# A change to a kernel

A Trainium2 kernel in raw Bass. Each change is traced through the code before it is run; then its result is given, and at the end why.

## The inputs

From the reference program:

~~~python
D_MODEL = 1024
BATCH = 1
SEQ = 512
DEPTH = 2
GRID_W = 64
CTX_LEN = 256
EPS = 1e-6
F32 = jnp.float32
HEAD_DIM = 64
GROUP_W = D_MODEL // 2
D_FF = 256 * ((8 * D_MODEL // 3 + 255) // 256)
N_MOD = 9
NA_HEADS = GROUP_W // HEAD_DIM
NA_WIN_R = 8
NA_WIN_C = 16
NA_QBLK = 16
NA_STRIP = NA_QBLK + NA_WIN_C
SSD_HEADS = GROUP_W // HEAD_DIM
SSD_P = HEAD_DIM
SSD_GROUPS = 2
SSD_STATE = 128
SSD_CONV = 4
SSD_CHUNK = 128
SSD_CONV_CH = GROUP_W + 2 * SSD_GROUPS * SSD_STATE
LRU_W = GROUP_W
LRU_BLOCKS = LRU_W // HEAD_DIM
LRU_BS = LRU_W // LRU_BLOCKS
LRU_CONV = 4
LRU_C = 8.0
DIFF_HEADS = GROUP_W // (2 * HEAD_DIM)
DIFF_QBLK = 128
ROPE_BASE = 10000.0
AB_SPLITS = (GROUP_W, GROUP_W, GROUP_W, GROUP_W, SSD_CONV_CH, 2 * SSD_HEADS)
AB_IN = sum(AB_SPLITS)
CD_SPLITS = (LRU_W, LRU_W, GROUP_W, GROUP_W, GROUP_W)
CD_IN = sum(CD_SPLITS)
kernel_name = 'hybrid_na_ssd_rglru_diffattn_prefix_dit'
~~~

The reference program's inputs, by name, type and shape:

~~~text
x: float32 [1, 512, 1024]
c: float32 [1, 1024]
ctx: float32 [1, 256, 1024]
c_ctx: float32 [1024]
w_mod: float32 [2, 1024, 9216]
b_mod: float32 [2, 9216]
norm_g: float32 [2, 3, 1024]
ffn_w1: float32 [2, 2, 1024, 2816]
ffn_w3: float32 [2, 2, 1024, 2816]
ffn_w2: float32 [2, 2, 2816, 1024]
ab_w_in: float32 [1, 1024, 3088]
ab_w_out: float32 [1, 1024, 1024]
na_q_g: float32 [1, 64]
na_k_g: float32 [1, 64]
na_rpb: float32 [1, 8, 15, 31]
ssd_conv_w: float32 [1, 4, 1024]
ssd_conv_b: float32 [1, 1024]
ssd_dt_bias: float32 [1, 2, 8]
ssd_a_log: float32 [1, 2, 8]
ssd_d: float32 [1, 8]
ssd_norm_g: float32 [1, 512]
cd_w_in: float32 [1, 1024, 2560]
cd_w_out: float32 [1, 1024, 1024]
lru_conv_w: float32 [1, 4, 512]
lru_conv_b: float32 [1, 512]
lru_wa: float32 [1, 2, 8, 64, 64]
lru_ba: float32 [1, 2, 512]
lru_wx: float32 [1, 2, 8, 64, 64]
lru_bx: float32 [1, 2, 512]
lru_lambda: float32 [1, 2, 512]
diff_q_g: float32 [1, 64]
diff_k_g: float32 [1, 64]
diff_lambda: float32 [1, 4, 64]
diff_subln_g: float32 [1, 128]
~~~

## The kernel

This version passes the check below. Parts that the changes do not touch are left out, as marked.

~~~python
from contextlib import ExitStack
import numpy as np
import concourse.bass as bass
import concourse.mybir as mybir
from concourse.alu_op_type import AluOpType as ALU
F32 = mybir.dt.float32
F32R = mybir.dt.float32r
ACT = mybir.ActivationFunctionType
AX = mybir.AxisListType
P = 128
D = 1024
NLAT, NCTX = 512, 256
T = NLAT + NCTX
# ... lines 14 to 20 left out
NT = T // P
TX = T + 16
# ... lines 23 to 60 left out
def build(nc, dr):
    ctx = ExitStack()
    with ctx:
        arena0 = 2048
        def at(name, shape, word, dt=F32):
            return nc.alloc_sbuf_tensor_at(name, shape, dt, offset=arena0 + 4 * word)
# ... lines 67 to 69 left out
        xh, uxh = at("xh", [P, KC, T], w, F32R), at("uxh", [P, KC, TX], w, F32R); w += KC * TX
        XL = w
        xl, uxl = at("xl", [P, KC, T], w, F32R), at("uxl", [P, KC, TX], w, F32R); w += KC * TX
# ... lines 73 to 80 left out
        TB = w
# ... lines 82 to 85 left out
        SQ = w
# ... lines 87 to 91 left out
        M = at("M", [P, 2 * NMT, 2], w); w += 4 * NMT
# ... lines 93 to 96 left out
        eps = at("eps", [P, 1], w); w += 8
# ... lines 98 to 101 left out
        def cst(n):
            return con[:, CCOL[n][0]:CCOL[n][1]]
# ... lines 104 to 120 left out
        pad = [at(f"pad{s}", [P, 774], TB + s * 776) for s in range(2)]
        cb = [at(f"cb{s}", [P, 771], TB + (2 + s) * 776) for s in range(2)]
        sqh, sql = at("sqh", [P, T], TB + 2 * 776, F32R), at("sql", [P, T], TB + 3 * 776, F32R)
        vsa = at("vsa", [P, 6, 512], XH + 4 * TX)
        vsb = at("vsb", [P, 4, 512], XL + 4 * TX)
# ... lines 126 to 128 left out
        nsT += [at(f"nsT{s + 2}", [P, 512], TB + 1792 + s * 512) for s in range(2)]
        rb = at("rb", [P, 8, RPB_RUN], SQ)
        bm = [at(f"bm{s}", [P, 512], TB + s * 512) for s in range(2)]
        namask = at("namask", [P, 3, 256], TB + 1024)
        vst = [at(f"vst{s}", [P, 512], ABX + s * 512) for s in range(2)]
        nst = at("nst", [P, 4, 8], TB + 2816)
# ... lines 135 to 138 left out
        hsa = at("hsa", [P, 6, 512], XH + 4 * TX)
        hsb = at("hsb", [P, 4, 512], XL + 4 * TX)
        hst = [[hsa[:, s, :] for s in range(5)], [hsa[:, 5, :]] + [hsb[:, s, :] for s in range(4)]]
        gy = at("gy", [P, 4, T], VT0)
        SET = (TB, SQ)
# ... lines 144 to 148 left out
        lng, rsg = at("lng", [P, T], TB), at("rsg", [P, T], TB + T)
        vg = [at(f"vg{s}", [P, T], TB + (2 + s) * T) for s in range(2)]
        w = H
        k2 = at("k2", [P, 4, T], w); w += 4 * T
        q2 = at("q2", [P, 4, NLAT], w); w += 4 * NLAT
# ... lines 154 to 158 left out
        hsum, hsuml = at("hsum", [P, 4, NLAT], w), at("hsuml", [P, 4, NLAT], w, F32R)
        xpad = [at(f"xpad{s}", [P, 774], w + s * 776) for s in range(2)] + pad; w += 4 * NLAT
        rope = at("rope", [P, 2, NLAT], w); w += 2 * NLAT
        t2b = at("t2b", [P, NLAT], w); w += NLAT
        assert w <= MR + 3 * D
# ... lines 164 to 174 stand in the diff
            for s_ in shape[1:]:
                n *= s_
            t_ = at(name, shape, fw[0], dt)
            fw[0] += (n + 7) // 8 * 8
            assert fw[0] <= LIMIT, (name, fw[0], LIMIT)
            return t_
        assert FREE <= LIMIT
        wdt, wdh, wdl = small("wdt", [P, P]), small("wdh", [P, P], F32R), small("wdl", [P, P], F32R)
# ... lines 183 to 191 stand in the diff
        par_landed, con_landed, x_landed, out_stored = sem("par_landed"), sem("con_landed"), sem("x_landed"), sem("out_stored")
        raw_landed = [sem("raw_landed0"), sem("raw_landed1")]
        hi_done, lo_done, mm_done = sem("hi_done"), sem("lo_done"), sem("mm_done")
        psum_free = [sem("psum_free0"), sem("psum_free1")]
        h_hi, h_ready = sem("h_hi"), sem("h_ready")
        mini_landed = [sem(f"mini_landed{q}") for q in range(len(MINI_GROUPS))]
        gmini_landed = sem("gmini_landed")
        mini_mm, mini_dot = sem("mini_mm"), sem("mini_dot")
        mod_landed = [sem(f"mod_landed{j}") for j in range(3)]
        mod_dot, mod_prod, mod_sum = sem("mod_dot"), sem("mod_prod"), sem("mod_sum")
        scb0_landed, scb0_ready, scb_landed, scb_ready = (sem("scb0_landed"), sem("scb0_ready"), sem("scb_landed"),
                                                          sem("scb_ready"))
        sc_ready, eps_set, prep_done = sem("sc_ready"), sem("eps_set"), sem("prep_done")
        sq_done, ssq_acc, norm_sum, act_chain, rstd_ready = (sem("sq_done"), sem("ssq_acc"), sem("norm_sum"),
                                                             sem("act_chain"), sem("rstd_ready"))
        u_scaled, u_hi, u_ready, u_read, u_gate = (sem(n) for n in ("u_scaled", "u_hi", "u_ready", "u_read", "u_gate"))
        v_ready, xn_hi, xn_ready, pad_set = sem("v_ready"), sem("xn_hi"), sem("xn_ready"), sem("pad_set")
        fw[0] = FREE
        t1b = [small(f"t1b{s}", [P, NLAT]) for s in range(2)]
        junk = small("junk", [P, P])
        coef = small("coef", [P, 8, 8])
        dl = small("dl", [P, 8])
        dg = small("dg", [P, 4])
        st2 = small("st2", [P, 4, 8])
        hsq, hrs = small("hsq", [P, 3, 16]), small("hrs", [P, 16])
        qg2 = small("qg2", [P, 2])
        fw[0] = FREE
        onq = [at(f"onq{s}", [P, 512], SQ + 2048 + 512 * s) for s in range(2)]
        onq += [small(f"onq{s + 2}", [P, 512]) for s in range(2)]
        wdt_landed, wdt_hi, wdt_lo, dt_mm, dt_copied, dt_turned, dt_abs, dt_exp, dt_set, dve_chain = (
            sem(n) for n in ("wdt_landed", "wdt_hi", "wdt_lo", "dt_mm", "dt_copied", "dt_turned", "dt_abs", "dt_exp", "dt_set", "dve_chain"))
        sql_set, kq_sq, kq_sum, kq_ln, kq_rs, kq_done = (sem(n) for n in ("sql_set", "kq_sq", "kq_sum", "kq_ln", "kq_rs", "kq_done"))
        pad_zero, conv_tap, conv_done, cv_ready = (sem(n) for n in ("pad_zero", "conv_tap", "conv_done", "cv_ready"))
        rb_landed, mask_landed, bm_zero, bm_ready = (sem(n) for n in ("rb_landed", "mask_landed", "bm_zero", "bm_ready"))
        vst_ready = sem("vst_ready")
        vt_done, vs_ready, s_done, nmax_ready, p_ready, pn_ready, tr_done, pt_ready, pv_done, inv_ready = (
            sem(n) for n in ("vt_done", "vs_ready", "s_done", "nmax_ready", "p_ready", "pn_ready", "tr_done", "pt_ready",
                             "pv_done", "inv_ready"))
        cat_hi, na_cat = sem("cat_hi"), sem("na_cat")
        tk_done, tk_ready, acs_mm, tm_set, dend_set, dw_set, xw_ready, st_mm, hm_set, h_set = (
            sem(n) for n in ("tk_done", "tk_ready", "acs_mm", "tm_set", "dend_set", "dw_set", "xw_ready",
                             "st_mm", "hm_set", "h_set"))
        r_mm, d_ready, l_ready, e_ready, m_ready, xdt_ready, y_mm, y_read, gz_done = (
            sem(n) for n in ("r_mm", "d_ready", "l_ready", "e_ready", "m_ready", "xdt_ready", "y_mm", "y_read", "gz_done"))
        cb_set, gsq_done, gn_sum, gn_rs, vg_ready, gcat_hi, ssd_cat = (
            sem(n) for n in ("cb_set", "gsq_done", "gn_sum", "gn_rs", "vg_ready", "gcat_hi", "ssd_cat"))
# ... lines 238 to 248 stand in the diff
        SUM_AT = {(10, 3): 0, (12, 2): 1, (13, 4): 2, (14, 4): 3, (15, 2): 4, (16, 2): 5, (17, 2): 6, (18, 2): 7}
        SWAP_AT = {(13, 5): 0, (14, 5): 1, (15, 6): 2, (16, 4): 3, (17, 1): 4, (18, 0): 5, (19, 0): 6, (19, 6): 7}
        TURN_AT = {(19, 2): 0, (19, 5): 1}
        AB = BASE["ab_in"]
        ABO = BASE["ab_out"]
        NU = 40
        NPR = NU // 2
# ... lines 256 to 276 left out
        def from_banks(buf, a, b):
            banks = buf[:].rearrange("p (h q) -> p h q", h=2)[:, :, 0:T // 2]
            return banks.rearrange("p h (j t) -> p j h t", t=P)[:, a // (2 * P):b // (2 * P)]
        block = ctx.enter_context(nc.Block())
# ... lines 281 to 349 left out
        def _(pe):
# ... lines 351 to 493 left out
            def na_pe():
# ... lines 495 to 508 left out
                def scores(p):
                    if 1 <= p < 17:
                        pe.wait_ge(nmax_ready, 2 * p)
                    if p >= 17:
                        pe.wait_ge(p_ready, 2 * p)
                    heads_ = []
                    for u in (2 * p, 2 * p + 1):
                        h = u % 8
                        hp = slice(64 * (h % 2), 64 * (h % 2) + 64)
                        heads_.append((G[0][:, 512 * (u % 2):512 * (u % 2) + 512], kq[hp, h // 2, :], kq[hp, 4 + h // 2, :]))
                    if p < 16:
                        n = p // 4
                        for bank, kk, qq in heads_:
                            pe.matmul(bank[:, 0:256].rearrange("p (r c) -> p r c", c=32), qq[:, P * n:P * n + P],
                                      strip(kk[:, 0:NLAT], 8, 32, STRIP0[n]), start=True, stop=True)
                        for bank, kk, qq in heads_:
                            pe.matmul(bank[:, 256:512], qq[:, P * n:P * n + P], kk[:, NLAT:T], start=True, stop=True
                                      ).then_inc(s_done, 1)
                    else:
                        for w_ in range(2):
                            for bank, kk, qq in heads_:
                                mm = pe.matmul(bank[:, 256 * w_:256 * w_ + 256], qq[:, NLAT + P * w_:NLAT + P * w_ + P],
                                               kk[:, NLAT:T], start=True, stop=True)
                                if w_ == 1:
                                    mm.then_inc(s_done, 1)
# ... lines 534 to 541 left out
                def values(p):
                    pe.wait_ge(pt_ready, 2 * p + 2)
                    if p >= 2:
                        pe.wait_ge(na_cat, p - 1)
                    for c in range(4):
                        for u in (2 * p, 2 * p + 1):
                            h = u % 8
                            o = NP[64 * (h % 2):64 * (h % 2) + 64, 512 * (p % 2):512 * (p % 2) + 256]
                            if p < 16:
                                g, w_, first, last = (2 * (p // 4) + c if c < 2 else 6 + c), 0, c == 0, c == 3
                            else:
                                g, w_, first, last = 8 + c % 2, c // 2, c % 2 == 0, c % 2 == 1
                            mm = pe.matmul(o[:, P * w_:P * w_ + P], vtile(g)[:, 64 * h:64 * h + 64],
                                           nsT[u % 4][:, P * c:P * c + P], start=first, stop=last)
                    mm.then_inc(pv_done, 1)
# ... lines 557 to 565 left out
            def ssd_pe():
# ... lines 567 to 598 left out
                def prep_y(u):
                    tt, g, st = u // 2, u % 2, u % 2
# ... lines 601 to 618 left out
                def y(u):
                    tt, g, st = u // 2, u % 2, u % 2
# ... lines 621 to 680 left out
            def head_sum(i):
# ... lines 682 to 685 left out
                if i < 4:
                    pe.wait_ge(sql_set, 8 + i + 1)
                    for a, e, _s in SEGS:
                        pe.matmul(NP[:, a:e], blkr[:], sqh[:, a:e], start=True, stop=False)
                        mm = pe.matmul(NP[:, a:e], blkr[:], sql[:, a:e], start=False, stop=True)
                else:
                    pe.wait_ge(kq_sq, 16 + 4 + i + 1)
                    mm = pe.matmul(NP[:, 0:NLAT], cst("blk"), sq[i % 2][:, 0:NLAT], start=True, stop=True)
                mm.then_inc(kq_sum, 1)
            def swap(i):
# ... lines 696 to 700 left out
                src = k2[:, i, 0:NLAT] if i < 4 else q2[:, i - 4, :]
                pe.matmul((B6, B7)[i % 2], cst("swap"), src, start=True, stop=True).then_inc(rope_mm, 1)
            def turn_v(q):
                pe.wait_ge(psum_free[q % 2], (CD + 16 + q) // 2 + 1)
                if q == 0:
                    pe.wait_ge(kq_ln, 16)
                elif q < 3:
                    pe.wait_ge(v2_ready, q)
                else:
                    pe.wait_ge(t2_set, 8)
                for tt in range(NT):
                    mm = pe.transpose((NP, NP, NP, B67)[q][:, P * tt:P * tt + P], vT2[:, q, P * tt:P * tt + P], cst("ident"))
                mm.then_inc(v2_done, 1)
            def cd_in_pe():
                gemm_unnormed(CD, 4, SEGS)
                gemm_staggered(CD + 2, SEGS, 4)
                for c in range(4, CD_IN_T):
                    def under(k):
                        if c in GATES_IN and k in (2, 6):
                            gates(GATES_IN[c], k // 4)
                        if (c, k) in SUM_AT:
                            head_sum(SUM_AT[c, k])
                        if (c, k) in SWAP_AT:
                            swap(SWAP_AT[c, k])
                        if (c, k) in TURN_AT:
# ... lines 726 to 793 stand in the diff
                        if k == KC - 1:
                            mm.then_inc(mm_done, 1)
                for c in range(2, CD_OUT_T):
                    weights_ready(CDO + c, c % 2, (CDO + c) // 2)
# ... lines 798 to 824 left out
        def out_bank(p):
            if p < 16:
                return NP[:, 512 * (p % 2):512 * (p % 2) + P].rearrange("p (r w) -> p r w", w=16)
            return NP[:, 512 * (p % 2):512 * (p % 2) + NCTX]
        @block.scalar
        def _(act):
            chained = [0]
            def chain(ins):
                chained[0] += 1
                ins.then_inc(act_chain, 1)
                act.wait_ge(act_chain, chained[0])
            def split_hi(t, slot, n, nk):
# ... lines 837 to 839 left out
                act.activation(wh[slot][:, 0:nk * P], raw[slot][:, 0:nk * P], ACT.Copy).then_inc(hi_done, 1)
# ... lines 841 to 848 left out
            def sum_mod(it, j, more):
                act.wait_ge(mod_prod, it * 3 + (j + 1))
                act.activation(mraw[:, j, :], mraw[:, j, :], ACT.Copy,
                               accum_out=M[:, bass.ds(it * 3 + (24 + j), 1), 1:2].rearrange("p a s -> p (a s)")
# ... lines 853 to 859 left out
            def up(b, hb, look, mods, ns, unnormed_first):
                def pair(i, nk, late=None, late_more=True, now=None, more=True):
                    split_hi(i * 2 + (b + 2), 0, i + (b // 2 + 1), nk)
                    act.wait_ge(mm_done, i * 2 + (b + 1))
                    if not (isinstance(i, int) and i == 0 and b == 0):
                        act.wait_ge(psum_free[1], i + b // 2)
                    up_out, up_in = (by_block(g1s[:, 0:T]), from_banks(G[0], 0, T)) if ns == T else (g1s[:, 0:ns], G[0][:, 0:ns])
                    act.activation(up_out, up_in, ACT.Silu).then_inc(psum_free[0], 1)
# ... lines 868 to 977 left out
            def ab_in_act():
# ... lines 979 to 987 left out
                def silu_conv(i):
                    act.wait_ge(conv_done, i + 1)
                    for a, e, o in ((0, NLAT, 0), (NLAT, T, 3)):
                        ins = act.activation(cv[:, i, a:e], cb[i % 2][:, a + o:e + o], ACT.Silu,
                                             bias=pr("scb")[:, i:i + 1])
# ... lines 993 to 1034 left out
            def na_act():
# ... lines 1036 to 1038 left out
                def expo(u):
# ... lines 1040 to 1042 left out
                    st = nst[:, u % 4, :]
# ... lines 1044 to 1068 left out
            def ssd_act():
# ... lines 1070 to 1076 left out
                for u in range(12):
                    st = u % 2
# ... lines 1079 to 1097 left out
            def cd_in_act():
# ... lines 1099 to 1106 left out
                def add_bias(i):
                    act.wait_ge(conv_done, 8 + i + 1)
                    for a, e, o in ((0, NLAT, 0), (NLAT, T, 3)):
                        ins = act.activation(xc[:, i, a:e], cb[i % 2][:, a + o:e + o], ACT.Identity,
                                             bias=pr("lcb")[:, i:i + 1])
# ... lines 1112 to 1132 left out
                def gates(p_):
                    for d in range(2):
                        for g, (dst, bias) in enumerate(((lR, "lba"), (lI, "lbx"))):
# ... lines 1136 to 1138 left out
                            act.activation(dst[d][:], (NP, B67)[g][:, 0:T], ACT.Sigmoid,
                                           bias=pr(bias)[:, 4 * d + p_:4 * d + p_ + 1]).then_inc(gate_sig, 1)
                    for d in range(2):
                        e = 4 * d + p_
                        act.wait_ge(gate_sig, 4 * p_ + 2 * d + 1)
                        act.activation(lA[d][:], lR[d][:], ACT.Exp, scale=coef[:, 6, e:e + 1]).then_inc(lru_a, 1)
                        act.wait_ge(lru_a, 2 * p_ + d + 1)
                        act.activation(lR[d][:], lR[d][:], ACT.Tanh, scale=coef[:, 7, e:e + 1]).then_inc(lru_t, 1)
# ... lines 1147 to 1150 left out
                def hi(p_):
                    act.wait_ge(lru_o, p_ + 1)
                    act.activation(gateh[:, p_, :], hsum[:, p_, :], ACT.Copy).then_inc(lru_hi, 1)
                act.wait_ge(xn_ready, 40)
                act.wait_ge(coef_set, 1)
                for c in range(2, CD_IN_T):
# ... lines 1157 to 1171 left out
                    if c == 6:
                        gates(1)
                        hi(0)
                    if c == 7:
                        root(1)
                    if c == 8:
# ... lines 1178 to 1180 left out
                        hi(1)
# ... lines 1182 to 1186 left out
                    if c == 10:
                        gates(3)
                        squares(2)
                        hi(2)
# ... lines 1191 to 1194 left out
                    if c == 12:
# ... lines 1196 to 1198 left out
                        hi(3)
# ... lines 1200 to 1204 left out
                        copy_v(0)
                        copy_v(1)
            def copy_v(q):
                act.wait_ge(v2_done, q + 1)
                act.activation(vtok[:, :, P * q:P * q + P],
# ... lines 1210 to 1246 stand in the diff
            act.activation(sc[:].rearrange("p k s -> p (k s)"), pr("cc"), ACT.Silu).then_inc(sc_ready, 1)
            act.wait_ge(x_landed, 16)
            for j in range(KC):
                square(j, 0, x[:, j, :], T)
            split_hi(0, 0, 0, KC)
# ... lines 1252 to 1270 left out
            down(CDO, KC, KC, 5, NLAT)
# ... lines 1272 to 1274 left out
        def _(dve):
            chained = [0]
            def chain(ins):
                chained[0] += 1
                ins.then_inc(dve_chain, 1)
                dve.wait_ge(dve_chain, chained[0])
            def split_lo(t, slot, nk):
                dve.wait_ge(hi_done, t + 1)
                dve.tensor_tensor(wl[slot][:, 0:nk * P], raw[slot][:, 0:nk * P],
                                  wh[slot][:, 0:nk * P].bitcast(F32), ALU.subtract).then_inc(lo_done, 1)
            def dot(tile, s, scv, out):
                return dve.scalar_tensor_tensor(B67[:], tile, 1.0, scv[:, s, :], ALU.mult, ALU.mult, accum_out=out)
# ... lines 1287 to 1298 left out
            def up(b, hb, look, mods, ns, unnormed_first):
                first = int(unnormed_first)
                def pair(i, nk):
# ... lines 1302 to 1306 left out
                    dve.wait_ge(psum_free[0], i + (b // 2 + 1))
                    if not (isinstance(i, int) and i == 0 and hb == 0):
                        dve.wait_ge(h_ready, i + hb)
                    if ns == T:
                        dve.tensor_tensor(by_block(hf[:, 0:T]), by_block(g1s[:, 0:T]), from_banks(G[1], 0, T), ALU.mult
                                          ).then_inc(psum_free[1], 1)
                    else:
                        dve.tensor_tensor(hf[:, 0:ns], g1s[:, 0:ns], G[1][:, 0:ns], ALU.mult).then_inc(psum_free[1], 1)
# ... lines 1315 to 1333 left out
            def scale_bank(s, n, ns, out):
                dve.wait_ge(mm_done, FIRST_TILE[n] + s + 1)
                dve.tensor_copy(pb[:, s, :], G[s][:, T:T + 2])
                for src, a, b in late_tokens(G[s], ns):
                    ins = dve.tensor_tensor(out[:, a:b], src, rstd[:, a:b], ALU.mult)
# ... lines 1339 to 1345 left out
            def hidden(n, segs):
                dve.wait_ge(psum_free[1], FIRST_TILE[n] // 2 + 1)
                dve.wait_ge(psum_free[0], FIRST_TILE[n] // 2 + 1)
                for a, b, c in segs:
                    ins = dve.scalar_tensor_tensor(hfu[:, a:b], hfu[:, a:b], pb[:, 1, c:c + 1], g1u[:, a:b], ALU.add, ALU.mult)
# ... lines 1351 to 1358 left out
            def down(d, look, same, n, segs, nn=None):
                for i in range(DOWN // 2):
                    for s in range(2):
# ... lines 1362 to 1364 left out
                        for a, b, c in segs:
# ... lines 1366 to 1370 left out
                            elif segs is SEGS:
                                xv = by_block(x[:, j, a:b])[:, 0]
                                ins = dve.scalar_tensor_tensor(xv, from_banks(G[s], a, b)[:, 0], modG[:, n, j, c:c + 1], xv,
                                                               ALU.mult, ALU.add)
                            else:
                                ins = dve.scalar_tensor_tensor(x[:, j, a:b], G[s][:, a:b], modG[:, n, j, c:c + 1],
# ... lines 1377 to 1428 left out
            def norm(n, segs, between):
                ns = segs[-1][1]
                c0 = (n // 3) * NMT + 3 * KC * (n % 3)
                def rest(j):
                    dve.wait_ge(v_ready, 8 * n + j + 1)
                    dve.wait_ge(xn_hi, 8 * n + j + 1)
                    for a, b, c in segs:
                        ins = dve.scalar_tensor_tensor(xl[:, j, a:b], vn[j % 4][:, a:b], M[:, c0 + j, c:c + 1],
                                                       xh[:, j, a:b].bitcast(F32), ALU.add, ALU.subtract)
                    ins.then_inc(xn_ready, 1)
                def scaled(j):
                    if j >= 4:
                        dve.wait_ge(xn_ready, 8 * n + j - 3)
                    for a, b, c in segs:
                        ins = dve.scalar_tensor_tensor(vn[j % 4][:, a:b], x[:, j, a:b], modA[:, n, j, c:c + 1], rstd[:, a:b],
# ... lines 1444 to 1482 left out
            def ab_in_dve():
# ... lines 1484 to 1490 left out
                def conv(i):
# ... lines 1492 to 1496 left out
                    for k in range(4):
# ... lines 1498 to 1500 left out
                        else:
                            ins = dve.scalar_tensor_tensor(dst[:], src[:, k:k + 771], tap, dst[:], ALU.mult, ALU.add)
# ... lines 1503 to 1506 left out
                for c in range(2, AB_IN_T):
# ... lines 1508 to 1534 left out
                    if c == 12:
                        dve.wait_ge(dt_turned, 1)
                        bias = pr("dtb").unsqueeze(1).to_broadcast([P, NT, 16])
# ... lines 1538 to 1549 left out
            def na_dve():
# ... lines 1551 to 1560 left out
                def biased_max(u):
                    dve.wait_ge(s_done, u + 1)
                    st, bank = nst[:, u % 4, :], G[0][:, 512 * (u % 2):512 * (u % 2) + 512]
# ... lines 1564 to 1574 left out
                def normalise(u):
                    st = nst[:, u % 4, :]
# ... lines 1577 to 1584 left out
                def out_lo(p):
                    dve.wait_ge(cat_hi, p + 1)
                    dve.tensor_tensor(cat_view(xl, p), out_bank(p), cat_view(xh, p).bitcast(F32), ALU.subtract
                                      ).then_inc(na_cat, 1)
# ... lines 1589 to 1596 left out
            def ssd_dve():
# ... lines 1598 to 1621 left out
                def decays(u):
                    tt, g, st = u // 2, u % 2, u % 2
# ... lines 1624 to 1635 left out
                def weights(u):
                    tt, g, st = u // 2, u % 2, u % 2
# ... lines 1638 to 1643 left out
                def read_y(tt):
                    dve.wait_ge(y_mm, 2 * tt + 2)
                    for c in range(4):
                        ins = dve.scalar_tensor_tensor(gy[:, c, P * tt:P * tt + P], cv[:, c, P * tt:P * tt + P],
# ... lines 1648 to 1669 left out
            def cd_consts():
                chain(dve.tensor_scalar(coef[:, 5, :], pr("lam"), -1.0, None, ALU.mult))
                dve.tensor_tensor(coef[:, 0, :], coef[:, 5, :], pr("lam"), ALU.max).then_inc(dl_set, 1)
                for q in range(2):
                    dve.scalar_tensor_tensor(t1b[q][:, 0:64], pr("dlam")[:, 128 * q:128 * q + 64], 1.0,
                                             pr("dlam")[:, 128 * q + 64:128 * q + 128], ALU.mult, ALU.mult,
                                             accum_out=dl[:, q:q + 1]).then_inc(dl_set, 1)
# ... lines 1677 to 1689 left out
            def scale_pad(c):
                dve.wait_ge(mm_done, CD + c + 1)
                dve.tensor_copy(pb[:, c, :], G[c][:, T:T + 2])
                for src, a, b in late_tokens(G[c], T):
                    o = 2 if a == 0 else 5
                    ins = dve.tensor_tensor(xpad[c][:, a + o:b + o], src, rstd[:, a:b], ALU.mult)
# ... lines 1696 to 1702 left out
            def cd_in_dve():
# ... lines 1704 to 1718 left out
                def conv(i):
# ... lines 1720 to 1726 left out
                    for k in range(4):
# ... lines 1728 to 1730 left out
                        else:
                            ins = dve.scalar_tensor_tensor(dst[:], src[:, k:k + 771], tap, dst[:], ALU.mult, ALU.add)
# ... lines 1733 to 1755 left out
                def scan(p_):
                    if p_ == 0:
                        dve.wait_ge(conv_done, 8 + 2)
                    for d in range(2):
# ... lines 1760 to 1762 left out
                        if d == 0:
# ... lines 1764 to 1766 left out
                            dve.tensor_tensor_scan(hsum[:, p_, :], A_[:, 0:NLAT], B_[:, 0:NLAT], X_[:, T - 1:T],
                                                   ALU.mult, ALU.add).then_inc(scan_l, 1)
                        else:
                            dve.tensor_tensor_scan(X_[:, T - 1:NLAT - 1:-1], A_[:, T - 1:NLAT - 1:-1],
                                                   B_[:, T - 1:NLAT - 1:-1], 0.0, ALU.mult, ALU.add).then_inc(scan_c, 1)
                            dve.wait_ge(scan_c, e + 1)
                            dve.tensor_tensor_scan(X_[:, NLAT - 1::-1], A_[:, NLAT - 1::-1], B_[:, NLAT - 1::-1],
                                                   X_[:, NLAT:NLAT + 1], ALU.mult, ALU.add).then_inc(scan_l, 1)
                    dve.wait_ge(scan_l, 2 * p_ + 2)
                    dve.tensor_tensor(hsum[:, p_, :], hsum[:, p_, :], lX[1][:, 0:NLAT], ALU.add).then_inc(lru_h, 1)
                def gated(p_):
                    dve.wait_ge(psum_free[p_ % 2], (CD + 4 + p_) // 2 + 1)
# ... lines 1779 to 1792 left out
                for c in range(2, CD_IN_T):
# ... lines 1794 to 1830 left out
                        lo(3)
                    if 13 <= c < 19:
                        kq_norm(c - 11)
                        rotate(c - 13)
# ... lines 1835 to 1885 stand in the diff
                dve.wait_ge(mini_landed[group(j)], 16 * len(MINI_GROUPS[group(j)]))
                for s in range(2):
                    if q + s:
                        dve.wait_ge(mini_dot, 2 * q + s)
# ... lines 1890 to 1896 left out
            for js, src in ((slice(1, 14, 2), pairs), (slice(0, 15, 2), M), (slice(15, 16), M)):
                n_ = len(range(16)[js])
                chain(dve.tensor_tensor(M[:, js, :], src[:, js, :], pr("bmod")[:, js].unsqueeze(2).to_broadcast([P, n_, 2]),
                                        ALU.add))
# ... lines 1901 to 1917 left out
            down(CDO, KC, KC, 4, LSEG, 5)
# ... lines 1919 to 1921 left out
        def _(pool):
            def add_squares(n, ns):
                for j in range(KC - 1):
# ... lines 1925 to 1927 left out
                    else:
                        pool.wait_ge(ssq_acc, 7 * n + j)
                        pool.tensor_tensor(ssq[:, 0:ns], ssq[:, 0:ns], sq[j % 2][:, 0:ns], ALU.add
# ... lines 1931 to 1936 left out
            def ab_pool():
# ... lines 1938 to 1962 left out
                for u in range(12):
                    tt, g, st = u // 2, u % 2, u % 2
# ... lines 1965 to 2015 left out
    def tiles(w_, cols=None):
# ... lines 2017 to 2102 left out
~~~

## The check

Each version is built for the chip and then run in the instruction-level simulator with its race detector on. The run must end, and the outputs must be finite and agree with the reference within bounds. A version can fail by a data race, a semaphore race, a deadlock, NaN or inf, wrong values, a read of memory that it has not written, or a refusal by the build. The simulator fills memory that was never written with NaN and refuses most reads of bytes that still belong to an earlier tile.

## Change 1, to the kernel above

~~~diff
--- before.py
+++ after.py
@@ -164,11 +164,10 @@
         lruw = [at(f"lruw{q}", [P, FH * P - D], MR + 3 * D + q * FH * P + D) for q in range(6)]
         lR, lA, lI, lX = ([at(f"{n}{d}", [P, T], LR + d * 4 * T + q * T) for d in range(2)]
                           for q, n in enumerate(("lR", "lA", "lI", "lX")))
-        ATT = (TB, XL + 4 * TX)
+        ATT = (TB, XL)
         pr2 = [[at(f"pb{q}{s}", [P, T], ATT[q] + s * T) for s in range(2)] for q in range(2)]
         wb = [at(f"wb{q}", [P, T], ATT[q] + 2 * T) for q in range(2)]
         wtb = [at(f"wtb{q}", [P, T], ATT[q] + 3 * T) for q in range(2)]
-        ovb = [at(f"ovb{s}", [P, 512], TB + s * T) for s in range(2)]
         fw = [FREE]
         def small(name, shape, dt=F32):
             n = 1
@@ -183,9 +182,10 @@
         TH = [P, NT, 16]
         dtu, dte, dts, dt2, dtp, dt, dA, ea = (small(n, TH) for n in ("dtu", "dte", "dts", "dt2", "dtp", "dt", "dA", "ea"))
         acs, tm, dend, cdec = (small(n, TH) for n in ("acs", "tm", "dend", "cdec"))
-        G = [ctx.enter_context(nc.psum_tensor(f"G{s}", [P, 1024], F32)) for s in range(2)]
-        NP = ctx.enter_context(nc.psum_tensor("NP", [P, 1024], F32))
-        B67 = ctx.enter_context(nc.psum_tensor("B67", [P, 1024], F32))
+        banks = ctx.enter_context(nc.psum_tensor("banks", [P, 4096], F32))
+        G = [banks[:, 1024 * s:1024 * s + 1024] for s in range(2)]
+        NP, B67 = banks[:, 2048:3072], banks[:, 3072:4096]
+        SC = [banks[:, 1536 * q:1536 * q + 1536] for q in range(2)]
         B6, B7 = B67[:, 0:512], B67[:, 512:1024]
         def sem(name):
             return ctx.enter_context(nc.semaphore(name))
@@ -238,11 +238,11 @@
         names = ("rope_landed lruw_landed coef_exp coef_set dl_set dl_exp dlam_set dg_set v2_done v2_ready rope_mm "
                  "t1_ready t2_set rope_done gate_mm gate_sig lru_a lru_t lru_a2 lru_m lru_ix lru_q lru_b scan_c scan_l "
                  "lru_h lru_o lru_hi cd_cat s2_done max2_ready p2_ready w_done tr2_done wt_ready pv2_done "
-                 "ss_ready rr_ready onr_done on_done oq_done ov_ready oq_hi cd_cat2")
+                 "ss_ready rr_ready onr_done on_done oq_done s2_bank oq_hi cd_cat2")
         (rope_landed, lruw_landed, coef_exp, coef_set, dl_set, dl_exp, dlam_set, dg_set, v2_done, v2_ready, rope_mm,
          t1_ready, t2_set, rope_done, gate_mm, gate_sig, lru_a, lru_t, lru_a2, lru_m, lru_ix, lru_q, lru_b, scan_c, scan_l,
          lru_h, lru_o, lru_hi, cd_cat, s2_done, max2_ready, p2_ready, w_done, tr2_done, wt_ready, pv2_done,
-         ss_ready, rr_ready, onr_done, on_done, oq_done, ov_ready, oq_hi, cd_cat2) = (sem(n) for n in names.split())
+         ss_ready, rr_ready, onr_done, on_done, oq_done, s2_bank, oq_hi, cd_cat2) = (sem(n) for n in names.split())
         CD, CDO = BASE["cd_in"], BASE["cd_out"]
         NA2 = 16
         GATES_IN = {4: 0, 7: 1, 9: 2, 11: 3}
@@ -726,68 +726,78 @@
                             turn_v(TURN_AT[c, k])
                     gemm(CD + c, c % 2, (CD + c) // 2, KC, xh, xl, LSEG if 4 <= c < 8 or 12 <= c < 16 else HALVES, under)
             def cd_mid_pe():
-                def scores(a):
+                def scores(a, part):
                     qt, h = a // 4, a % 4
-                    for s in range(2):
-                        if a == 0:
-                            pe.wait_ge(psum_free[s], CDO // 2)
-                        else:
-                            pe.wait_ge(p2_ready, 2 * a + s - 1)
-                    if a < 4:
-                        pe.wait_ge(rope_done, 5 + a)
-                    for b_ in range(0, T, 256):
-                        for s in range(2):
-                            hp = slice(64 * s, 64 * s + 64)
-                            mm = pe.matmul(G[s][:, b_:b_ + 256], q2[hp, h, P * qt:P * qt + P], k2[hp, h, b_:b_ + 256],
-                                           start=True, stop=True)
-                            if b_ == 512:
-                                mm.then_inc(s2_done, 1)
+                    if part == 0:
+                        if a < 2:
+                            for s in range(2):
+                                pe.wait_ge(psum_free[s], CDO // 2)
+                        if a == 1:
+                            pe.wait_ge(v2_ready, 3)
+                        if a >= 2:
+                            pe.wait_ge(p2_ready, 2 * a - 2)
+                        if a < 4:
+                            pe.wait_ge(rope_done, 5 + a)
+                    for s, b_ in ((0, 512), (1, 256), (0, 0), (1, 512), (0, 256), (1, 0))[3 * part:3 * part + 3]:
+                        hp = slice(64 * s, 64 * s + 64)
+                        if (s, b_) == (1, 0):
+                            pe.wait_ge(s2_bank, a + 1)
+                        mm = pe.matmul(SC[a % 2][:, T * s + b_:T * s + b_ + 256], q2[hp, h, P * qt:P * qt + P],
+                                       k2[hp, h, b_:b_ + 256], start=True, stop=True)
+                        if (s, b_) == (0, 512):
+                            mm.then_inc(s2_bank, 1)
+                    if part:
+                        mm.then_inc(s2_done, 1)
                 def turn(a):
                     pe.wait_ge(w_done, a + 1)
                     if a:
-                        pe.wait_ge(wt_ready, a)
+                        pe.wait_ge(on_done, a)
                     else:
-                        pe.wait_ge(v2_ready, 3)
+                        pe.wait_ge(v2_ready, 4)
                     for k in range(NT):
-                        mm = pe.transpose(NP[:, P * k:P * k + P], wb[a % 2][:, P * k:P * k + P], cst("ident"))
+                        mm = pe.transpose(B67[:, P * k:P * k + P], wb[a % 2][:, P * k:P * k + P], cst("ident"))
                     mm.then_inc(tr2_done, 1)
                 def values(a):
                     pe.wait_ge(wt_ready, a + 1)
-                    if a >= 2:
-                        pe.wait_ge(on_done, a - 1)
-                    else:
-                        pe.wait_ge(v2_ready, 4)
                     h = a % 4
                     for k in range(NT):
-                        mm = pe.matmul((B6, B7)[a % 2][:, 0:P], wtb[a % 2][:, P * k:P * k + P],
+                        mm = pe.matmul(B67[:, T:T + P], wtb[a % 2][:, P * k:P * k + P],
                                        vtok[:, k, P * h:P * h + P], start=(k == 0), stop=(k == NT - 1))
                     mm.then_inc(pv2_done, 1)
                 for a in range(NA2 + 3):
                     if a < NA2:
-                        scores(a)
+                        scores(a, 0)
+                    if 3 <= a:
+                        values(a - 3)
+                    if a < NA2:
+                        scores(a, 1)
                     if a == 0:
                         turn_v(2)
                         turn_v(3)
                     if 2 <= a <= NA2 + 1:
                         turn(a - 2)
-                    if 3 <= a:
-                        values(a - 3)
-                for qt in range(4):
-                    pe.wait_ge(onr_done, qt + 1)
-                    if qt >= 2:
-                        pe.wait_ge(ov_ready, qt - 1)
-                    for h in range(4):
-                        mm = pe.transpose((B6, B7)[qt % 2][:, P * h:P * h + P], onq[qt][:, P * h:P * h + P], cst("ident"))
-                    mm.then_inc(oq_done, 1)
+                    if a == NA2 + 1:
+                        turn_o(0)
+            def turn_o(qt):
+                pe.wait_ge(onr_done, qt + 1)
+                if qt >= 2:
+                    pe.wait_ge(cd_cat2, qt - 1)
+                for h in range(4):
+                    mm = pe.transpose(NP[:, 512 * (qt % 2) + P * h:512 * (qt % 2) + P * h + P], onq[qt][:, P * h:P * h + P],
+                                      cst("ident"))
+                mm.then_inc(oq_done, 1)
             def cd_out_pe():
                 def step(s, k):
                     return gemm_step(s, k, KC, gateh if k < 4 else xh, hsuml if k < 4 else xl, LSEG)
                 for s in range(2):
                     weights_ready(CDO + s, s, CDO // 2)
+                turn_o(1)
+                turn_o(2)
                 for k in range(KC):
                     if k == 0:
                         pe.wait_ge(cd_cat, 4)
                     if k == 4:
+                        turn_o(3)
                         pe.wait_ge(cd_cat2, 4)
                     for s in range(2):
                         mm = step(s, k)
@@ -1210,37 +1220,50 @@
                                (NP, NP, NP, B67)[q][:, 0:T].rearrange("p (t e) -> p t e", e=P), ACT.Copy).then_inc(v2_ready, 1)
             def cd_mid_act():
                 def att(a):
-                    if a < NA2:
-                        for s in range(2):
-                            act.wait_ge(max2_ready, 2 * a + s + 1)
-                            if a >= 2:
-                                act.wait_ge(w_done, a - 1)
-                            act.activation(pr2[a % 2][s][:], G[s][:, 0:T], ACT.Exp, bias=st2[:, a % 4, s:s + 1],
-                                           accum_out=st2[:, a % 4, 2 + s:3 + s]).then_inc(p2_ready, 1)
                     if 2 <= a <= NA2 + 1:
                         act.wait_ge(tr2_done, a - 1)
                         if a >= 4:
                             act.wait_ge(pv2_done, a - 3)
-                        act.activation(wtb[a % 2][:], NP[:, 0:T], ACT.Copy).then_inc(wt_ready, 1)
+                        act.activation(wtb[a % 2][:], B67[:, 0:T], ACT.Copy).then_inc(wt_ready, 1)
+                    if a < NA2:
+                        act.wait_ge(max2_ready, a + 1)
+                        if a >= 2:
+                            act.wait_ge(w_done, a - 1)
+                        for s in range(2):
+                            act.activation(pr2[a % 2][s][:], SC[a % 2][:, T * s:T * s + T], ACT.Exp, bias=st2[:, a % 4, s:s + 1],
+                                           accum_out=st2[:, a % 4, 2 + s:3 + s]).then_inc(p2_ready, 1)
                     if a >= 4:
-                        b = a - 4
-                        act.wait_ge(on_done, b + 1)
-                        if b:
-                            act.wait_ge(ss_ready, b)
-                        act.activation(junk[:], onq[b // 4][:, P * (b % 4):P * (b % 4) + P], ACT.Square,
-                                       accum_out=hsq[:, 0, b:b + 1]).then_inc(ss_ready, 1)
+                        head_squares(a - 4)
+                def head_squares(b):
+                    act.wait_ge(on_done, b + 1)
+                    if b:
+                        act.wait_ge(ss_ready, b)
+                    act.activation(junk[:], onq[b // 4][:, P * (b % 4):P * (b % 4) + P], ACT.Square,
+                                   accum_out=hsq[:, 0, b:b + 1]).then_inc(ss_ready, 1)
+                def head_norm(a, b):
+                    act.wait_ge(ss_ready, b)
+                    chain(act.activation(hsq[:, 1, a:b], hsq[:, 0, a:b], ACT.Ln, bias=eps[:, 0:1], scale=1.0 / P))
+                    act.activation(hrs[:, a:b], hsq[:, 1, a:b], ACT.Exp, scale=-0.5).then_inc(rr_ready, 1)
+                def hi(qt):
+                    act.wait_ge(oq_done, qt + 1)
+                    act.activation(xh[:, 4:8, P * qt:P * qt + P],
+                                   NP[:, 512 * (qt % 2):512 * (qt % 2) + 512].rearrange("p (h t) -> p h t", h=4), ACT.Copy,
+                                   scale=dg[:, 0:1]).then_inc(oq_hi, 1)
                 copy_v(2)
-                for a in range(NA2 + 4):
+                for a in range(NA2):
                     att(a)
                     if a == 0:
                         copy_v(3)
-                act.wait_ge(ss_ready, NA2)
-                chain(act.activation(hsq[:, 1, :], hsq[:, 0, :], ACT.Ln, bias=eps[:, 0:1], scale=1.0 / P))
-                act.activation(hrs[:], hsq[:, 1, :], ACT.Exp, scale=-0.5).then_inc(rr_ready, 1)
-                for qt in range(4):
-                    act.wait_ge(ov_ready, qt + 1)
-                    act.activation(xh[:, 4:8, P * qt:P * qt + P], ovb[qt % 2][:].rearrange("p (h t) -> p h t", h=4), ACT.Copy
-                                   ).then_inc(oq_hi, 1)
+                head_norm(0, 12)
+                att(NA2)
+                att(NA2 + 1)
+                hi(0)
+                head_squares(NA2 - 2)
+                hi(1)
+                head_squares(NA2 - 1)
+                head_norm(12, 16)
+                hi(2)
+                hi(3)
             act.wait_ge(scb0_landed, 16)
             act.activation(scb0[:], scb0[:], ACT.Silu).then_inc(scb0_ready, 1)
             act.wait_ge(par_landed, 16)
@@ -1835,51 +1858,57 @@
                     if c >= 18:
                         rotate(c - 12)
             def cd_mid_dve():
-                def att(a):
-                    if a >= 4:
-                        b = a - 4
-                        dve.wait_ge(pv2_done, b + 1)
-                        dve.tensor_scalar(onq[b // 4][:, P * (b % 4):P * (b % 4) + P], (B6, B7)[b % 2][:, 0:P],
-                                          st2[:, b % 4, 4:5], None, ALU.mult).then_inc(on_done, 1)
-                    if a < NA2:
-                        for s in range(2):
-                            dve.wait_ge(s2_done, 2 * a + s + 1)
-                            dve.tensor_reduce(st2[:, a % 4, s:s + 1], G[s][:, 0:T], AX.X, ALU.max, negate=True
-                                              ).then_inc(max2_ready, 1)
-                    if 1 <= a <= NA2:
-                        b = a - 1
-                        st = st2[:, b % 4, :]
-                        dve.wait_ge(p2_ready, 2 * b + 2)
-                        if b >= 4:
-                            dve.wait_ge(on_done, b - 3)
-                        dve.reciprocal(st[:, 4:6], st[:, 2:4]).then_inc(inv_ready, 1)
-                        dve.wait_ge(inv_ready, NU + 2 * b + 1)
-                        dve.scalar_tensor_tensor(st[:, 6:7], st[:, 5:6], dl[:, 5:6], st[:, 2:3], ALU.mult, ALU.mult
-                                                 ).then_inc(inv_ready, 1)
-                        dve.wait_ge(inv_ready, NU + 2 * b + 2)
-                        if b >= 2:
-                            dve.wait_ge(tr2_done, b - 1)
-                        dve.scalar_tensor_tensor(wb[b % 2][:], pr2[b % 2][1][:], st[:, 6:7], pr2[b % 2][0][:], ALU.mult, ALU.add
-                                                 ).then_inc(w_done, 1)
-                dve.wait_ge(dlam_set, 1)
-                for a in range(NA2 + 4):
-                    att(a)
-                dve.wait_ge(dg_set, 1)
-                dve.wait_ge(rr_ready, 1)
-                for qt in range(4):
+                def weigh(b):
+                    st = st2[:, b % 4, :]
+                    dve.wait_ge(p2_ready, 2 * b + 2)
+                    if b >= 4:
+                        dve.wait_ge(on_done, b - 3)
+                    dve.reciprocal(st[:, 4:6], st[:, 2:4]).then_inc(inv_ready, 1)
+                    dve.wait_ge(inv_ready, NU + 2 * b + 1)
+                    dve.scalar_tensor_tensor(st[:, 6:7], st[:, 5:6], dl[:, 5:6], st[:, 2:3], ALU.mult, ALU.mult
+                                             ).then_inc(inv_ready, 1)
+                    dve.wait_ge(inv_ready, NU + 2 * b + 2)
+                    if b >= 2:
+                        dve.wait_ge(tr2_done, b - 1)
+                    dve.scalar_tensor_tensor(wb[b % 2][:], pr2[b % 2][1][:], st[:, 6:7], pr2[b % 2][0][:], ALU.mult, ALU.add
+                                             ).then_inc(w_done, 1)
+                def out(b):
+                    dve.wait_ge(pv2_done, b + 1)
+                    dve.tensor_scalar(onq[b // 4][:, P * (b % 4):P * (b % 4) + P], B67[:, T:T + P],
+                                      st2[:, b % 4, 4:5], None, ALU.mult).then_inc(on_done, 1)
+                def biggest(a):
+                    dve.wait_ge(s2_done, a + 1)
+                    dve.tensor_reduce(st2[:, a % 4, 0:2], SC[a % 2].rearrange("p (s t) -> p s t", s=2), AX.X, ALU.max,
+                                      negate=True).then_inc(max2_ready, 1)
+                def normed(qt):
+                    dve.wait_ge(rr_ready, 1 if qt < 3 else 2)
                     ap = onq[qt][:].rearrange("p (h d) -> p h d", h=4)
                     dve.tensor_tensor(ap, ap, heads(hrs[:, 4 * qt:4 * qt + 4], 4, P), ALU.mult).then_inc(onr_done, 1)
-                for qt in range(5):
-                    if qt < 4:
-                        dve.wait_ge(oq_done, qt + 1)
-                        if qt >= 2:
-                            dve.wait_ge(cd_cat2, qt - 1)
-                        dve.tensor_scalar(ovb[qt % 2][:], (B6, B7)[qt % 2], dg[:, 0:1], None, ALU.mult).then_inc(ov_ready, 1)
-                    if qt:
-                        q = qt - 1
-                        dve.wait_ge(oq_hi, qt)
-                        dve.tensor_tensor(xl[:, 4:8, P * q:P * q + P], ovb[q % 2][:].rearrange("p (h t) -> p h t", h=4),
-                                          xh[:, 4:8, P * q:P * q + P].bitcast(F32), ALU.subtract).then_inc(cd_cat2, 1)
+                def out_lo(qt):
+                    dve.wait_ge(oq_hi, qt + 1)
+                    dve.scalar_tensor_tensor(xl[:, 4:8, P * qt:P * qt + P],
+                                             NP[:, 512 * (qt % 2):512 * (qt % 2) + 512].rearrange("p (h t) -> p h t", h=4),
+                                             dg[:, 0:1], xh[:, 4:8, P * qt:P * qt + P].bitcast(F32), ALU.mult, ALU.subtract
+                                             ).then_inc(cd_cat2, 1)
+                dve.wait_ge(dlam_set, 1)
+                dve.wait_ge(dg_set, 1)
+                for a in range(NA2 + 2):
+                    if 1 <= a <= NA2:
+                        weigh(a - 1)
+                    if a >= 3:
+                        out(a - 3)
+                    if a < NA2:
+                        biggest(a)
+                    if a == NA2:
+                        normed(0)
+                normed(1)
+                normed(2)
+                out(NA2 - 1)
+                out_lo(0)
+                out_lo(1)
+                normed(3)
+                out_lo(2)
+                out_lo(3)
             dve.memset(eps[:], EPS).then_inc(eps_set, 1)
             dve.wait_ge(scb0_ready, 1)
             for q, j in enumerate(DVE_MINI):
~~~

### Trace

1. Hunks in order.
- Arena: `ATT` second base moves from `XL + 4 * TX` to `XL`, and `ovb` goes.
- PSUM: one tensor `banks` [P, 4096]. G[0] is banks 0-1, G[1] 2-3, NP 4-5, B67 6-7. `SC[0]` is banks 0-2, `SC[1]` 3-5.
- Semaphores: `ov_ready` is replaced by `s2_bank`.
- PE: scores in two parts into `SC[a % 2]`, turn and values in B67, `turn_o` in NP halves, partly inside `cd_out_pe`.
- ACT: copy before exps, one `max2_ready` per a, split `head_norm`, `hi` reading PSUM.
- DVE: `weigh`, `out`, `biggest`, `normed`, `out_lo`.

2. Arena. With T = 768 and TX = 784, `pb1*`, `wb1`, `wtb1` fill XL to XL+3072, which is exactly `xl[:, 0:4]`. `out_lo` writes `xl[:, 4:8]`, from XL+3072, so they do not meet. Could cd_in gemms still read `xl[:, 0:4]`? The first write there is exp(1), after `act.wait_ge(max2_ready, 2)`, hence `s2_done` 2, from PE matmuls behind every cd_in gemm. The Trainium skill (TensorE) states that matmuls start and end in program order. Closed. `vtok` receives its first copies while cd_in's last gemm is due to read xh/xl, so an early `hi(0)` into `xh[:, 4:8]` should not meet it; its own address line is left out.

3. PSUM views. 4096 fp32 is 16 KiB, the whole partition and the same total as before. G, NP and B67 become APs; `B6[:, 0:P]` already sliced an AP, so `buf[:]` and the like follow. Score offsets in SC: (0,512) at 512, (1,256) at 1024, (0,0) at 0, (1,512) at 1280, (0,256) at 256, (1,0) at 768. None crosses a 512-word bank.

4. Do two row tiles meet in a bank? s = 0 uses rows 0-63, s = 1 rows 64-127. Bank 0 holds only s = 0 and bank 2 only s = 1. Bank 1 holds (0,512) and (1,0), and `pe.wait_ge(s2_bank, a + 1)` stands before the latter, with the increment on the former, issued in part 0. No hang and no collision. Each matmul is a complete group, so cleared bits do no harm.

5. SC reuse. a = 0 and 1 wait for both `psum_free`; a = 1 also waits `v2_ready` 3, needed because bank 4-5 is NP, holding turn_v(2) until copy_v(2). a = 2 waits `p2_ready` 2, both exps of 0. a = 15 waits 28, both exps of 13. Exp waits `max2_ready`, so DVE's read came earlier. DVE reading SC[1] beside ACT or PE in SC[0] shares no bank.

6. B67. turn writes words 0-767 (banks 6 and 7), values writes 768-895 (bank 7). turn(0) waits `v2_ready` 4, after copy_v(3). values(b) waits `wt_ready` b+1, so ACT has left. turn(b) waits `on_done` b, so out(b-1) has read, and values(b-1) is complete. Every bank 7 access is therefore in a chain: turn, copy, values, out, next turn.

7. Is there a cycle? Middle trip i = 6:
- PE: scores(6,0) needs exp(4); values(3) needs copy(3), in ACT trip 5; scores(6,1); turn(4) needs weigh(4), in DVE trip 5, and out(3), in DVE trip 6.
- DVE: weigh(5) needs exp(5) from ACT trip 5 and turn(3) from PE trip 5; out(3) needs values(3), which PE issues before turn(4); biggest(6) needs scores(6).
- ACT: copy(4) needs turn(4) and values(2); exps(6) need biggest(6) and weigh(4); squares(2) needs out(2).

Every edge points backward. First trips: ACT copy_v(2) precedes att(0), so scores(1) is released. Copy_v(3) follows att(0), which needs only scores(0).

8. Buffers. `pr2[a%2]` is rewritten after `w_done` a-1, its last reader. `wb` after `tr2_done` b-1. `wtb` after `pv2_done` a-3, that is values(a-4). `st2` slot a%4: biggest(a) follows weigh(a-1), which waited for `p2_ready` 2a; the reciprocal waits `on_done` b-3. Same-engine reads of `st` keep the `inv_ready` waits.

9. Tail.
- ACT after att(15) has squares 0 to 11, so `head_norm(0, 12)` waits `ss_ready` 12 and gives `rr_ready` 1. DVE trip 16 does weigh(15), out(13), normed(0). out(13) needs values(13), PE trip 16, from copy(13), ACT trip 15. No cycle.
- PE trip 17: values(14), turn(15) (needs out(14), DVE trip 17), turn_o(0) into bank 4. SC[1]'s last reader is exp(15), covered by turn(15)'s `w_done` 16.
- ACT att(17) copies 15 and PE trip 18 runs values(15). DVE's normed(1), normed(2) need only `rr_ready` 1; then out(15).
- hi(0) needs turn_o(0). squares(14) needs out(14). hi(1) needs turn_o(1), in `cd_out_pe`. squares(15) needs out(15), and `head_norm(12, 16)` gives `rr_ready` 2. out_lo(1) needs hi(1). normed(3) needs `rr_ready` 2. turn_o(3) needs onr 4 and `cd_cat2` 2. hi(3), out_lo(3) follow, then `cd_cat2` 4.

10. Does `weights_ready(CDO + s, ...)` before turn_o(1) close a cycle? It would if tiles CDO and CDO+1 were split by ACT or DVE only after cd_mid. Those call lines are left out. The printed `split_hi(i * 2 + (b + 2), ...)` shows splitting two tiles ahead, and `down` has a `look` argument for tiles beyond, which suggests that both splits precede cd_mid. The suspicion is not shown, but it remains the main uncertainty.

11. NP halves. turn_o(2) into bank 4 waits `cd_cat2` 1, after hi(0) and out_lo(0). turn_o(3) into bank 5 waits 2. hi(qt) precedes out_lo(qt) through `oq_hi`. Gemms at k < 4 go to banks 0-3, so transposes at k == 4 disturb no open group. PE's later NP use follows `cd_cat2` 4. `onq[3]` is read at that point, before the first cd_out tile is finished.

12. Operands. `biggest` gives [P,2] from [P,2,768], matching `st2[..., 0:2]`. `out_lo` has one PSUM input plus SBUF `xh` and scalar `dg`, which keeps to the skill's limit of one PSUM tensor input for VectorE. ACT's `scale=dg[:, 0:1]` is ordered through `dg_set`, normed, `onr_done`, turn_o, `oq_done`. Values: high part rounds psum*dg and low subtracts it from the same product, so the sum is unchanged. The `dg_set` wait moved earlier; its increment is in left-out lines, but the name sits with `cd_consts`, before cd_mid.

13. Weighing. No fault appears in the printed lines. The riskiest access is the second row tile in bank 1, closed by `pe.wait_ge(s2_bank, a + 1)`. A hang through unseen weight splits is the residual risk. The forecast is a pass.

Verdict before the run: it passes the check (chance of passing: 79 in 100).

### Result

The version passed the check. It also gave the right result on a Trainium2 chip.

## Why change 1 passed

A near version failed with a data race:

~~~text
PsumBankConflict: PSUM bank conflict (core 0): PE WRITE(banks) and the earlier PE WRITE(banks) both use PSUM bank 1, partitions 0-31, and nothing orders them: the earlier instruction is PE instruction #12836 and engine PE is only synchronized with PE instructions through #12833. PSUM collision: two Tensor Engine matmuls from different row tiles (stationary operands at SBUF partitions 0 and 64, tiling mode 64x128) write the same PSUM bank quadrant (partitions 0-127 and 0-127) without ordering. The PE array runs different row tiles of one tiling mode concurrently; on trn2 this is NRT error 1004 (PSUM_COLLISION) at 4 or more fp32 columns per matmul and silently wrong sums at 1-2 columns.
[cut]
~~~

From that version to this one:

~~~diff
--- before.py
+++ after.py
@@ -239,9 +239,9 @@
                  "t1_ready t2_set rope_done gate_mm gate_sig lru_a lru_t lru_a2 lru_m lru_ix lru_q lru_b scan_c scan_l "
                  "lru_h lru_o lru_hi cd_cat s2_done max2_ready p2_ready w_done tr2_done wt_ready pv2_done "
-                 "ss_ready rr_ready onr_done on_done oq_done oq_hi cd_cat2")
+                 "ss_ready rr_ready onr_done on_done oq_done s2_bank oq_hi cd_cat2")
         (rope_landed, lruw_landed, coef_exp, coef_set, dl_set, dl_exp, dlam_set, dg_set, v2_done, v2_ready, rope_mm,
          t1_ready, t2_set, rope_done, gate_mm, gate_sig, lru_a, lru_t, lru_a2, lru_m, lru_ix, lru_q, lru_b, scan_c, scan_l,
          lru_h, lru_o, lru_hi, cd_cat, s2_done, max2_ready, p2_ready, w_done, tr2_done, wt_ready, pv2_done,
-         ss_ready, rr_ready, onr_done, on_done, oq_done, oq_hi, cd_cat2) = (sem(n) for n in names.split())
+         ss_ready, rr_ready, onr_done, on_done, oq_done, s2_bank, oq_hi, cd_cat2) = (sem(n) for n in names.split())
         CD, CDO = BASE["cd_in"], BASE["cd_out"]
         NA2 = 16
@@ -739,8 +739,12 @@
                         if a < 4:
                             pe.wait_ge(rope_done, 5 + a)
-                    for s, b_ in ((0, 0), (1, 256), (0, 512), (1, 512), (0, 256), (1, 0))[3 * part:3 * part + 3]:
+                    for s, b_ in ((0, 512), (1, 256), (0, 0), (1, 512), (0, 256), (1, 0))[3 * part:3 * part + 3]:
                         hp = slice(64 * s, 64 * s + 64)
+                        if (s, b_) == (1, 0):
+                            pe.wait_ge(s2_bank, a + 1)
                         mm = pe.matmul(SC[a % 2][:, T * s + b_:T * s + b_ + 256], q2[hp, h, P * qt:P * qt + P],
                                        k2[hp, h, b_:b_ + 256], start=True, stop=True)
+                        if (s, b_) == (0, 512):
+                            mm.then_inc(s2_bank, 1)
                     if part:
                         mm.then_inc(s2_done, 1)
~~~

`SC[a % 2]` packs two score blocks of T = 768 words into three 512-word banks, so the middle bank takes blocks from both halves (s = 0 and s = 1) of head `h`: (0,512) at words 512 to 767 and (1,0) at 768 to 1023. Their operands come from `hp = slice(64 * s, 64 * s + 64)`, rows 0-63 and 64-127, which are different row tiles. The Trainium skill (PSUM, TensorE) states that row tiles run concurrently and that software must keep them from writing one bank and quadrant at the same time. Queue order is not enough.

The protection is `pe.wait_ge(s2_bank, a + 1)` before (1,0), met by `mm.then_inc(s2_bank, 1)` on (0,512) itself, so it fires on completion. The first hunk only creates that semaphore. Moving (0,512) to the front of part 0 puts four matmuls, and `values(a - 3)` on the trips that have it, between increment and wait. That should shorten the wait (not run).

The near version has the same layout without the wait, with (0,512) third and (1,0) sixth. Its message names PE writes to `banks`, PSUM bank 1, and stationary operands at partitions 0 and 64. In `SC[0]` that is likely (0,512) against (1,0), the only mixed bank there. `SC[1]` has the same exposure in bank 4.

The trace in hindsight. The forecast was right. Step 4 decided it: it found that bank 1 alone mixes s = 0 and s = 1 and closed that with the `s2_bank` wait, the very line whose absence the near run reports. Recounted, the waits of 28 at a = 15 (exps 0 to 13), `ss_ready` 12 after att(15) and the 3072-word ATT span hold. 

Step 10 rested on the left-out lines that split tiles CDO and CDO+1 for the printed `weights_ready` calls, step 2 on the left-out address of `vtok`, and step 12 on the unseen increment of `dg_set`. The pass settles these: turn_o(1) behind `weights_ready` closes no cycle, and neither an early write to `xh[:, 4:8]` nor the earlier `dg_set` wait breaks the run. The chip run also gave the right result.

To carry over. When score blocks whose stationary operands start at different row offsets are packed so that they share a PSUM bank, list the blocks per bank and check that each mixed pair of one tiling mode in the same quadrant is ordered by a PE wait that shows the earlier matmul complete, or by an explicit drain, not by PE queue order.
